# A change to a kernel

A Trainium2 kernel in Tile. Each change is traced through the code before it is run; then its result is given, and at the end why.

## The inputs

From the reference program:

~~~python
D_MODEL = 1024
BATCH = 1
SEQ = 512
DEPTH = 1
N_HEADS = 8
HEAD_DIM = 64
ATTN_WIDTH = N_HEADS * HEAD_DIM
MOBA_BLOCK = 256
MOBA_TOPK = 3
Q_BLOCK = 128
POOL_WINDOWS = (2, 4, 8, 16)
N_POOL_GROUPS = 4
POOL_WIDTH = D_MODEL // 2
POOL_GROUP = POOL_WIDTH // N_POOL_GROUPS
N_BUCKETS = 32
MAX_DISTANCE = 128
D_FF = 2816
CONV_WIDTH = 3
N_BRANCHES = 2
ALPHA = (2.0 * DEPTH) ** 0.25
BETA = (8.0 * DEPTH) ** -0.25
LN_EPS = 1e-5
IN_COLS = 3 * ATTN_WIDTH + POOL_WIDTH + N_BRANCHES * D_MODEL
NEG = -1e30
kernel_name = "hybrid_moba_pool_gated_deepnorm"
_drawn_inputs = setup_inputs
def setup_inputs(seed: int = 0) -> dict:
    key = jax.random.key(seed)
    ks = jax.random.split(key, 20)
    f32 = jnp.float32
    nrm = lambda k, shape, s: jax.random.normal(k, shape, f32) * s
    x = jax.random.normal(ks[0], (BATCH, SEQ, D_MODEL), f32)
    w_in = nrm(ks[1], (DEPTH, D_MODEL, IN_COLS), D_MODEL ** -0.5)
    col_scale = jnp.ones((IN_COLS,), f32).at[2 * ATTN_WIDTH:3 * ATTN_WIDTH].set(BETA)
    w_in = w_in * col_scale
    rel_bias = nrm(ks[2], (N_HEADS, N_BUCKETS), 0.5)
    w_pool_group = nrm(ks[3], (DEPTH, N_POOL_GROUPS, POOL_GROUP, POOL_GROUP), POOL_GROUP ** -0.5)
    pool_scale = 1.0 + nrm(ks[4], (DEPTH, POOL_WIDTH), 0.02)
    w_branch_attn = nrm(ks[5], (DEPTH, ATTN_WIDTH, D_MODEL), ATTN_WIDTH ** -0.5 * BETA)
    w_branch_pool = nrm(ks[6], (DEPTH, POOL_WIDTH, D_MODEL), POOL_WIDTH ** -0.5 * BETA)
    w_out = nrm(ks[7], (DEPTH, D_MODEL, D_MODEL), D_MODEL ** -0.5 * BETA)
    ln1_g = 1.0 + nrm(ks[8], (DEPTH, D_MODEL), 0.02)
    ln1_b = nrm(ks[9], (DEPTH, D_MODEL), 0.02)
    w_ffn_in = nrm(ks[10], (DEPTH, D_MODEL, 2 * D_FF), D_MODEL ** -0.5)
    conv_w = nrm(ks[11], (DEPTH, CONV_WIDTH, D_FF), CONV_WIDTH ** -0.5)
    conv_b = nrm(ks[12], (DEPTH, D_FF), 0.01)
    w_ffn_out = nrm(ks[13], (DEPTH, D_FF, D_MODEL), D_FF ** -0.5 * BETA)
    ln2_g = 1.0 + nrm(ks[14], (DEPTH, D_MODEL), 0.02)
    ln2_b = nrm(ks[15], (DEPTH, D_MODEL), 0.02)
    return {"x": x, "w_in": w_in, "rel_bias": rel_bias, "w_pool_group": w_pool_group,
            "pool_scale": pool_scale, "w_branch_attn": w_branch_attn, "w_branch_pool": w_branch_pool,
            "w_out": w_out, "ln1_g": ln1_g, "ln1_b": ln1_b, "w_ffn_in": w_ffn_in,
            "conv_w": conv_w, "conv_b": conv_b, "w_ffn_out": w_ffn_out,
            "ln2_g": ln2_g, "ln2_b": ln2_b}
def setup_inputs(seed=0):
    import zlib
    import numpy as np
    out = dict(_drawn_inputs(seed))
    spreads = {}
    factors = {'rel_bias': 8.0,
     'pool_scale': 25.232,
     'w_branch_attn': 3.195,
     'ln1_g': 2.857,
     'ln1_b': 2.706,
     'conv_b': 22.808,
     'ln2_g': 8.253,
     'ln2_b': 8.231}
    for name, (base, spread) in spreads.items():
        noise = np.random.default_rng([zlib.crc32(name.encode()), seed]).standard_normal(out[name].shape)
        drawn = base * np.exp(spread * noise) if base else spread * noise
        out[name] = __import__('jax').numpy.asarray(drawn.astype(out[name].dtype))
    for name, factor in factors.items():
        out[name] = (out[name] * factor).astype(out[name].dtype)
    return out
~~~

## The kernel

This version passes the check below. Parts that the changes do not touch are left out, as marked.

~~~python
import math
from contextlib import ExitStack
import concourse.bass as bass
import concourse.tile as tile
from concourse import mybir
from concourse._compat import with_exitstack
F32 = mybir.dt.float32
F32R = mybir.dt.float32r
AF = mybir.ActivationFunctionType
ALU = mybir.AluOpType
PSUM = bass.MemoryType.PSUM
P = 128
S = 512
D = 1024
KT = D // P
NT = S // P
H = 8
DH = 64
DFF = 2816
NF = DFF // P
POOL_WINDOWS = (2, 4, 8, 16)
N_BUCKETS = 32
MAX_DISTANCE = 128
ALPHA = 2.0 ** 0.25
EPS = 1e-5
NEG = -1e30
STRIP = 640
PAD = 16
LEAD = 3
RING = 5
SLOT = D + 64
BESIDE = 2
TMP = 7
PLAIN = (3, 2)
WARM = 7
RAW = 1
KH = NF // 2
TAIL = 8
GSEVEN = 1
BRANCH = (("z", 0), ("z", 1), ("z", 2), ("br", 6), ("o", 0), ("o", 1), ("o", 2), ("br", 7))
SEVEN = tuple(range(2, 19))
COVER = 4
AHEAD = {"A": 4, "X": 5, "D": 6}
EARLY = {("i", 1, "X"): 3, ("i", 1, "D"): 2, ("i", 2, "A"): 3, ("i", 2, "X"): 2, ("i", 2, "D"): 3}
SUMMED = (("i", 1),)
PRODUCTS = ("T3", "B11", "B21", "T1", "T2", "B22", "T4")
@with_exitstack
def layer_kernel(ctx: ExitStack, tc: tile.TileContext, xT, x, w_v, w_c, rel_bias, invcnt, w_group,
                 pscale, w_br, w_out, lnr, w_fi, convp, w_fo, out):
    nc = tc.nc
    const = ctx.enter_context(tc.tile_pool(name="const", bufs=1))
    wp = ctx.enter_context(tc.tile_pool(name="wp", bufs=1))
    edge = ctx.enter_context(tc.tile_pool(name="edge", bufs=1, side="right"))
    edge.tile([P, 8], F32, name="edge_t")
    actp = ExitStack()
    act = actp.enter_context(tc.tile_pool(name="act", bufs=1, side="right"))
    ps = ctx.enter_context(tc.tile_pool(name="ps", bufs=8, space=PSUM))
    dram = ctx.enter_context(tc.tile_pool(name="dram", bufs=1, space=bass.MemoryType.DRAM))
    def bank(name):
        return ps.tile([P, S], F32, tag="ps", name=name)
    def flip(v):
        (pst, pn), (_, n) = v.ap
        return bass.AP(tensor=v.tensor, offset=v.offset + P - 1, ap=[[pst, pn], [P, n // P], [-1, P]])
    def split(hi, lo, src, copy=None):
        if copy:
            copy(hi, src)
        else:
            state["hi"] = nc.scalar.activation(hi, src, AF.Copy)
        state["lo"] = nc.vector.tensor_tensor(lo, src, hi.bitcast(F32), op=ALU.subtract)
        return state["lo"]
# ... lines 71 to 73 left out
    at = {}
    pair_of = {}
    def add(key, *tiles):
        at[key] = len(chunks)
        chunks.extend(tiles)
    def add_seven(key, *two):
        pair_of[key] = two
        for q in "AXDY":
            add((*key, q), (key, q))
# ... lines 83 to 88 left out
    for n, j in fill:
        add((n, j), w_c[first[n] + j])
    for n, key in enumerate(BRANCH[:-1]):
        add(key, w_br[n])
    for f in range(GSEVEN, KT):
# ... lines 94 to 107 left out
    def slot(i, n, near=False):
        o = BESIDE if near else 0
        return tuple(wp.tile([P, SLOT], F32R, tag=f"w{q}", name=f"w{q}{i}", bufs=RING)[:, o:o + n]
                     for q in ("hi", "lo"))
    state = {"next": 0, "limit": WO0 - 1}
    def fetch(pool=None, early=None):
        i = state["next"]
        state["next"] = i + 1
        for q, ahead in AHEAD.items():
            while coming[q]:
# ... lines 118 to 122 left out
                with ExitStack() as held:
                    if (n, f, q) == ("i", 1, "X"):
                        held.enter_context(tc.issue_after(state["neg"].ins))
                    if (n, f, q) in (("i", 1, "D"), ("i", 2, "A"), ("i", 2, "X"), ("i", 2, "D")):
                        held.enter_context(tc.issue_after(state["plain"].ins))
                    if (n, f, q) == ("i", 2, "X"):
                        held.enter_context(tc.issue_after(state["sum"].ins))
# ... lines 130 to 135 left out
        raw = wp.tile([P, D], F32, tag="wraw", name=f"wraw{i}", bufs=3)
        if pool is None:
            hi, lo = slot(i, D, FI0 <= i < FI0 + COVER)
        else:
            hi = pool.tile([P, D], F32R, name=f"whi{i}")
            lo = pool.tile([P, D], F32R, name=f"wlo{i}")
        parts = 2 if early else 1
        for c in range(parts):
            sl = slice(c * (D // parts), (c + 1) * (D // parts))
            (nc.scalar if early else nc.sync).dma_start(raw[:, sl], chunks[i][:, sl])
            split(hi[:, sl], lo[:, sl], raw[:, sl])
# ... lines 147 to 153 left out
    def araw(f):
        return wp.tile([P, D], F32, tag="wraw", name=f"araw{f}", bufs=3)
    homes = {(n, "A"): araw for n in "igf"}
    def fetch_raw(key, q):
# ... lines 158 to 165 left out
        elif key in SUMMED:
            state["plain"] = nc.sync.dma_start(r[:, :S], u[:, :S])
        else:
            v = r.rearrange("p (a c) -> p a c", a=2)
            (pst, pn), (est, _) = u.ap
            state["plain"] = nc.sync.dma_start(
                v, bass.AP(tensor=u.tensor, offset=u.offset, ap=[[pst, pn], [0, 2], [est, S]]))
            state["acc"] = nc.gpsimd.dma_start(
                v, bass.AP(tensor=a.tensor, offset=a.offset, ap=[[pst, pn], [u.offset + S - a.offset, 2], [est, S]]),
                accum_op=ALU.add)
    def fetch_seven(i, key, q):
        n = S if q == "D" else D
        raw = raws[key, "A" if q == "Y" else q]
        if q == "X" and key in SUMMED:
            with tc.issue_after(state["Y"].ins):
                for c, o in ((slice(S, D), raws[key, "D"]), (slice(0, S), raws[key, "A"][:, :S])):
                    nc.vector.tensor_tensor(raw[:, c], raw[:, :S], o, op=ALU.add)
        if q == "Y":
            with ExitStack() as held:
                if key == ("f", COVER // 2):
                    held.enter_context(tc.issue_after(state["h"].ins))
                for c, o in ((slice(0, S), raws[key, "X"][:, S:]), (slice(S, D), raw[:, :S])):
                    nc.vector.tensor_tensor(raw[:, c], o, raw[:, c], op=ALU.add)
        hi, lo = slot(i, n, True)
# ... lines 190 to 194 left out
        return hi, lo
    def half(name, sl):
        return w_fo[int(name[1]) - 1, 2 - int(name[2])][:, sl]
    def piece(c):
        return slice(c * D, min((c + 1) * D, KH * S))
    def fetch_fo(i, name, c):
        sl = piece(c)
        n = sl.stop - sl.start
        step = {"T3": "=B11", "B11": "+B12", "T1": "+B22", "T2": "+B21", "T4": None}
        if name in step:
            raw = tw[:, sl]
        else:
            raw = wp.tile([P, D], F32, tag="wraw", name=f"wraw{i}", bufs=3)[:, :n]
            nc.sync.dma_start(raw, half(name, sl))
        hi, lo = slot(i, n)
        split(hi, lo, raw)
        then = step.get(name)
        if then and then[0] == "+":
            nc.gpsimd.dma_start(raw, half(then[1:], sl), accum_op=ALU.add)
        elif then:
            nc.sync.dma_start(raw, half(then[1:], sl))
        return hi, lo
    def weights(i):
        while state["next"] <= min(i + LEAD, state["limit"]):
            fetch()
        return ready[i]
    def mm3(out_, w, a, start, stop, pin=False, **kw):
        (wh, wl), (ah, al) = w, a
        ins = nc.tensor.matmul(out_, wh, ah, start=start, stop=False, **kw)
        if pin:
            tc.keep_in_program_order(ins)
        nc.tensor.matmul(out_, wh, al, start=False, stop=False, **kw)
        state["mm"] = nc.tensor.matmul(out_, wl, ah, start=False, stop=stop, **kw)
    def split3(v, a):
        return tuple(t.rearrange("p (a c) -> p a c", a=a) for t in v)
    t1, t2 = slice(0, 256), slice(256, 512)
    k1, k2 = slice(0, 4), slice(4, 8)
    parts = ("nT1", "T3", "nT2", "T4")
    def flush():
        if pending:
            pending.pop()()
    def t_form(n, tt, b11, b12, b21, b22, cut=True, c=slice(0, 256)):
        if n in ("nT1", "T3"):
            v, a = {"nT1": (b11, b11), "T3": (b12, b22)}[n]
            nc.vector.tensor_tensor(v, a, b12, op=ALU.subtract)
        else:
            v, a = {"nT2": (b22, b11), "T4": (b21, b22)}[n]
            nc.vector.scalar_tensor_tensor(v, a, -1.0, v, op0=ALU.mult, op1=ALU.subtract)
        if cut:
            split(*(t[:, :, c] for t in tt[n]), v)
        return v
    def s_mm(key, q, part, act_, b, start, pin=False):
        wh, wl = split3(weights(at[(*key, q)]), 4 if q == "D" else KT)
        for k in range(4):
            mm3(b, (wh[:, 4 * part + k, :], wl[:, 4 * part + k, :]), (act_[0][:, k, :], act_[1][:, k, :]),
                start and k == 0, k == 3, pin and k == 0, skip_group_check=not start)
    def seven_a(key, whole, y):
        ba, bc = (bank(f"s{q}{key[0]}{key[1]}") for q in "ac")
        s_mm(key, "A", 0, (whole[0][:, k1, t1], whole[1][:, k1, t1]), ba[:, 256:], True)
        nc.scalar.activation(y, ba[:, 256:], AF.Copy)
        s_mm(key, "A", 1, (whole[0][:, k2, t1], whole[1][:, k2, t1]), bc[:, :256], True)
        return ba, bc
    def seven(key, whole, tt, y, u, done, between=None, begun=None):
        ba, bc = begun or seven_a(key, whole, y)
        bb = bank(f"sb{key[0]}{key[1]}")
        chain, low, c11 = ba[:, 256:], bb[:, :256], bc[:, :256]
        def b_(k, t):
            return whole[0][:, k, t], whole[1][:, k, t]
        flush()
        s_mm(key, "X", 0, tt["T3"], low, True)
        state["low"] = nc.scalar.activation(u[:, t2], low, AF.Copy)
        s_mm(key, "Y", 0, tt["nT2"], chain, False)
        nc.scalar.activation(u[:, t1], chain, AF.Copy)
        s_mm(key, "D", 0, tt["T4"], low, False)
        nc.vector.tensor_tensor(u[:, t1], u[:, t1], low, op=ALU.add)
# ... lines 270 to 274 left out
        def close():
            s_mm(key, "Y", 1, b_(k2, t2), chain, False, between)
            done(ba, u)
        pending.append(close)
    xT_hi = act.tile([P, KT, S], F32R, tag="actT_hi", name="xT_hi")
    xT_lo = act.tile([P, KT, S], F32R, tag="actT_lo", name="xT_lo")
    keepp = ExitStack()
    keepz = keepp.enter_context(tc.tile_pool(name="keepz", bufs=1, reuse_waits="tile"))
    zT = keepz.tile([P, 4, S], F32, tag="zT", name="zT")
    quad = ExitStack()
    gq = quad.enter_context(tc.tile_pool(name="gq", bufs=1, side="right", reuse_waits="tile"))
    qraw = [gq.tile([P, D], F32, name=f"quad{n}") for n in range(4)]
    quads = [t.rearrange("p (k t) -> p k t", k=4) for t in qraw]
    gX, gD = gq.tile([P, D], F32, name="gX"), gq.tile([P, S], F32, name="gD")
    attn = ExitStack()
    av = attn.enter_context(tc.tile_pool(name="av", bufs=3, side="right", reuse_waits="tile"))
    strips = {}
    pooling = ExitStack()
    pb = pooling.enter_context(tc.tile_pool(name="pb", bufs=1, side="right", reuse_waits="tile"))
    wg = pb.tile([P, 4, P], F32, name="wg")
    phase = ExitStack()
    pw = phase.enter_context(tc.tile_pool(name="pw", bufs=1, reuse_waits="tile"))
    ti = {n: tuple(pw.tile([P, 4, 256], F32R, name=f"i{n}_{q}") for q in ("hi", "lo")) for n in parts}
    xr = [pw.tile([P, 4, S], F32, name=f"xr{n}") for n in range(2)]
    eps_t = const.tile([P, 1], F32, name="eps_t")
    nc.gpsimd.memset(eps_t, EPS)
    dummy = const.tile([P, 1], F32, name="dummy")
    nc.scalar.activation(dummy, eps_t, AF.Copy)
    wb_ = bank("warm_ps")
    for i in range(WARM):
        nc.tensor.matmul(wb_, *(nc.const_aps.tensor(1.0, [P, n], mybir.dt.bfloat16) for n in (P, S)),
                         start=True, stop=True)
    def load_x(kt, xk, c=slice(0, S), copy=None):
        state["x"] = nc.sync.dma_start(xk[:, c], xT[kt * P:(kt + 1) * P, c])
        state["xlo"] = split(xT_hi[:, kt, c], xT_lo[:, kt, c], xk[:, c], copy)
    for kt in range(KT):
        xk = xr[kt // 4][:, kt % 4, :]
        if kt == 0:
            load_x(kt, xk, slice(0, 256), nc.vector.tensor_copy)
            fetch(early=lambda: load_x(kt, xk, slice(256, 512), nc.vector.tensor_copy))
        else:
            load_x(kt, xk)
# ... lines 317 to 320 left out
    rel = const.tile([H, N_BUCKETS], F32, name="rel")
    nc.sync.dma_start(rel, rel_bias)
    cinv = const.tile([P, PAD], F32, name="cinv")
    nc.sync.dma_start(cinv, bass.AP(tensor=invcnt.tensor, offset=invcnt.offset, ap=[[0, P], [1, PAD]]))
    psc = const.tile([P, 4], F32, name="psc")
    nc.sync.dma_start(psc, pscale)
    cvp = const.tile([P, NF, 4], F32, name="cvp")
    nc.sync.dma_start(cvp, convp)
    ident = const.tile([P, P], F32, name="ident")
    nc.gpsimd.memset(ident, 1.0)
    nc.gpsimd.affine_select(ident, ident, pattern=[[-1, P]], base=0, channel_multiplier=1,
                            compare_op=ALU.is_equal, fill=0.0)
    nc.sync.dma_start(wg, w_group)
    behind.close()
    F_d = dram.tile([H, STRIP], F32, name="F_d")
    def load_strip(h):
        strips[h] = av.tile([P, S], F32, tag="strip", name=f"strip{h}", bufs=4)
        nc.gpsimd.dma_start(strips[h], bass.AP(tensor=F_d.tensor, offset=F_d.offset + h * STRIP,
                                               ap=[[1, P], [1, S]]))
    def make_table():
        F_sb = av.tile([P, S], F32, tag="strip", name="F_sb", bufs=4)
        (pst, pn), _ = rel.ap
        runs, lo_ = _bucket_runs(), 0
        while runs:
            b, n = runs.pop(0)
            step = 0
            if n == 1:
                while runs and runs[0] == [b + n, 1]:
                    step, n = -1, n + 1
                    runs.pop(0)
            at_ = rel.offset + b - step * (n - 1)
            nc.vector.tensor_copy(F_sb[:H, S - lo_ - n:S - lo_],
                                  bass.AP(tensor=rel.tensor, offset=at_, ap=[[pst, pn], [step, n]]))
            lo_ += n
        return F_sb
    def write_table(F_sb):
        nc.gpsimd.dma_start(F_d[:, :S], F_sb[:H, :])
    def write_end():
        neg = av.tile([P, S], F32, tag="strip", name="neg", bufs=4)
        nc.vector.memset(neg[:H, :STRIP - S], NEG)
        state["neg"] = nc.sync.dma_start(F_d[:, S:], neg[:H, :STRIP - S])
    state["limit"] = 3
    vv = av.tile([P, NT, H * DH], F32, name="vv", bufs=1)
    bs = [bank(f"v{j}") for j in range(NT)]
    for kt in range(KT):
        wh, wl = split3(weights(kt // 2), 2)
        wh, wl = wh[:, kt % 2, :], wl[:, kt % 2, :]
        xs_ = [(xT_hi[:, kt, j * P:(j + 1) * P], xT_lo[:, kt, j * P:(j + 1) * P]) for j in range(NT)]
        last = kt == KT - 1
        if last:
            for j in range(NT):
                mm3(bs[j], xs_[j], (wh, wl), False, True)
                nc.scalar.activation(vv[:, j, :], bs[j], AF.Copy)
        else:
            whole = RAW if kt == 0 else 0
            for j in range(whole):
                ins = nc.tensor.matmul(bs[j], xr[0][:, 0, j * P:(j + 1) * P], state["w0"], start=True, stop=False)
                tc.keep_in_program_order(ins)
            for n, (a, b) in enumerate(((0, 0), (1, 0), (0, 1))):
                for j in range(whole, NT):
                    ins = nc.tensor.matmul(bs[j], xs_[j][a], (wh, wl)[b], start=kt == 0 and n == 0, stop=False)
                    if kt == 0:
                        tc.keep_in_program_order(ins)
    gslot = {}
    dif = {}
    QK = {}
    def split_heads(p, *behind):
        qh, ql, kh, kl = QK[p] = [av.tile([P, S], F32R, tag=t, name=f"{t}_{p}", bufs=1)
                                  for t in ("qh", "ql", "kh", "kl")]
        with ExitStack() as held:
            for ins in behind:
                held.enter_context(tc.issue_after(ins.ins))
            for hi, lo, raw, scale in ((kh, kl, raw_k[p], -1.0), (flip(qh), flip(ql), raw_q[p], DH ** -0.5)):
                nc.scalar.activation(hi, raw, AF.Copy, scale=scale)
                nc.vector.scalar_tensor_tensor(lo, raw, scale, hi.bitcast(F32), op0=ALU.mult, op1=ALU.subtract)
    sums = {}
    def pool_sum(j, b, sign=1.0, eng=None):
        eng = eng or nc.gpsimd
        w = POOL_WINDOWS[j]
        pt = pb.tile([P, PAD + S], F32, tag="tmp", name=f"pt{j}", bufs=TMP)
        nc.gpsimd.memset(pt[:, :PAD], 0.0)
        state["pt"] = nc.scalar.activation(pt[:, PAD:], b, AF.Copy, scale=sign)
        cur, sh = pt, 1
        while sh < w:
            nxt = pb.tile([P, PAD + S], F32, tag="tmp", name=f"pw{j}_{sh}", bufs=TMP)
# ... lines 406 to 408 left out
        sums[j] = pt, cur
    def pool_dif(j, *behind):
        w = POOL_WINDOWS[j]
        pt, cur = sums.pop(j)
        with ExitStack() as held:
            for ins in behind:
                held.enter_context(tc.issue_after(ins.ins))
            d, x_ = cur[:, PAD:], pt[:, PAD:]
            nc.vector.tensor_tensor(d[:, :w - 1], d[:, :w - 1], cinv[:, :w - 1], op=ALU.mult)
            nc.vector.scalar_tensor_tensor(d[:, w - 1:], d[:, w - 1:], 1.0 / w, x_[:, w - 1:], op0=ALU.mult,
                                           op1=ALU.subtract)
            nc.vector.tensor_tensor(d[:, :w - 1], d[:, :w - 1], x_[:, :w - 1], op=ALU.subtract)
            dif[j] = d
    def pool_out(j):
        b = bank(f"zb{j}")
        nc.tensor.matmul(b, wg[:, j, :], dif[j], start=True, stop=True)
        nc.scalar.activation(zT[:, j, :], b, AF.Copy, scale=psc[:, j:j + 1])
    def in_tile(kind, j):
        wh, wl = split3(weights(at[kind, j]), KT)
        b = bank(f"{kind}{j}")
        for kt in range(KT):
            mm3(b, (wh[:, kt, :], wl[:, kt, :]), (xT_hi[:, kt, :], xT_lo[:, kt, :]), kt == 0, kt == KT - 1)
        if kind == "p":
            return b
        else:
            gslot[j] = gates[:, len(gslot), :]
            nc.scalar.activation(gslot[j], b, AF.Copy)
    blocks = [xr[k][:, :, t] for k in range(2) for t in (t1, t2)]
    with tc.issue_after(state["xlo"].ins):
        formed = [t_form(parts[0], ti, *blocks, cut=False)]
    formed += [t_form(n, ti, *blocks, cut=False) for n in parts[1:3]]
    for n in range(2):
        split(*ti[parts[n]], formed[n])
    state["limit"] = at["i", 0, "A"]
    with tc.issue_after(state["lo"].ins), tc.issue_after(state["hi"].ins):
        fetch()
    formed.append(t_form(parts[3], ti, *blocks, cut=False))
    for n in range(2, 4):
        split(*ti[parts[n]], formed[n])
# ... lines 448 to 462 left out
    def heads_done(p, ba):
        raw_q[p] = qraw[p][:, :S]
        state["copy"] = nc.scalar.activation(raw_q[p], ba, AF.Copy)
    Ps = {}
    nms = {}
    exps = {}
    PTs = {}
    copies = {}
    offs = [0, P, 3 * P, 6 * P]
    def scores(p, between=None):
        two = (2 * p, 2 * p + 1)
        dst = {}
        for h in two:
            if h + 2 < H:
                load_strip(h + 2)
            b01 = bank(f"sc{h}_01")
            dst[h] = [b01[:, :2 * P], b01[:, 2 * P:], bank(f"sc{h}_2")[:, :3 * P], bank(f"sc{h}_3")]
        qh, ql, kh, kl = QK[p]
        for i in range(NT):
            if between and i == NT - 1:
                between()
            n = max(2, i + 1) * P
            q = slice(i * P, (i + 1) * P)
            for m, (a, b) in enumerate(((ql, kh), (qh, kl), (qh, kh))):
                for e, h in enumerate(two):
                    own = slice(e * DH, (e + 1) * DH)
                    with ExitStack() as held:
                        if between and not (e or m or i):
                            held.enter_context(tc.issue_after(state["mm"].ins))
                        ins = nc.tensor.matmul(dst[h][i], a[own, q], b[own, :n], start=m == 0, stop=m == 2)
                    if e or m or i:
                        tc.keep_in_program_order(ins)
        for h in two:
            maxima(h, dst[h], state["add"] if between else None)
    def maxima(h, dst, behind):
        pp = aw.tile([P, 10 * P], F32, tag="pp", name=f"pp{h}")
        nm = aw.tile([P, NT], F32, tag="nm", name=f"nm{h}")
        rs = aw.tile([P, NT], F32, tag="rs", name=f"rs{h}")
        for i in range(NT):
            n = (i + 1) * P
            with ExitStack() as held:
                if behind and i == 2:
                    held.enter_context(tc.issue_after(behind.ins))
                nc.vector.tensor_tensor_reduce(out=pp[:, offs[i]:offs[i] + n], in0=dst[i][:, :n],
                                               in1=strips[h][:, S - n:], scale=1.0, scalar=-3.0e38,
                                               op0=ALU.add, op1=ALU.max, accum_out=nm[:, i:i + 1])
        nms[h] = nc.vector.tensor_scalar(nm, nm, -1.0, None, op0=ALU.mult)
        Ps[h] = pp, nm, rs
    def softmax(h):
        pp, nm, rs = Ps[h]
        for i in range(NT):
            n = (i + 1) * P
            exps[h] = nc.scalar.activation(pp[:, offs[i]:offs[i] + n], pp[:, offs[i]:offs[i] + n], AF.Exp,
                                           bias=nm[:, i:i + 1], accum_out=rs[:, i:i + 1])
    def normalize(h):
        pp, nm, rs = Ps[h]
        with ExitStack() as held:
            if h > 1:
                held.enter_context(tc.issue_after(copies[(h & ~1) - 2][1].ins))
            nc.vector.reciprocal(rs, rs)
        for i in range(NT):
            n = (i + 1) * P
            state["norm"] = nc.gpsimd.tensor_scalar(pp[:, offs[i]:offs[i] + n], pp[:, offs[i]:offs[i] + n], rs[:, i:i + 1], 1.0,
                                    op0=ALU.mult, op1=ALU.mult)
    begun = {}
    def own(n):
        return xr[1][:, 2, n % 2 * 256:n % 2 * 256 + 256]
    def begin(n):
        begun[n] = seven_a(("i", n), (xT_hi, xT_lo), own(n))
        flush()
    for n in range(1 + pairs):
        if n == 0:
            u, done = xr[1][:, 3, :], lambda ba, u: pool_sum(0, ba)
        else:
            u = raw_k[n - 1] = qraw[n - 1][:, S:]
            done = lambda ba, u, p=n - 1: heads_done(p, ba)
        seven(("i", n), (xT_hi, xT_lo), ti, own(n), u, done, begun=begun.get(n))
        if n == 0:
            behind_sum.close()
            pool_dif(PLAIN[0], state["Y"])
            pool_sum(PLAIN[1], second)
            with tc.issue_after(state["acc"].ins):
                write_table(table)
        elif n == 1:
            pool_out(PLAIN[0])
            pool_dif(PLAIN[1], state["add"])
            pool_dif(0, state["add"])
            pool_sum(1, xr[1][:, 3, :], -1.0)
            add1 = state["add"]
        elif n == 2:
            pool_out(PLAIN[1])
            pool_dif(1, add1)
            with tc.issue_after(state["acc"].ins):
                load_strip(0)
                load_strip(1)
            split_heads(0, state["add"], state["copy"])
        elif n == 3:
            pool_out(0)
            pool_out(1)
            pooling.close()
            aw = attn.enter_context(tc.tile_pool(name="aw", bufs=4, side="right", reuse_waits="tile"))
            scores(0, lambda: begin(pairs))
            split_heads(1)
    phase.close()
    keep = keepp.enter_context(tc.tile_pool(name="keep", bufs=1, reuse_waits="tile"))
    gates = keep.tile([P, H, S], F32, name="gates")
    oT_lo = keep.tile([P, 4, S], F32R, name="oT_lo")
    zT_hi = keep.tile([P, 4, S], F32R, name="zT_hi")
    zT_lo = keep.tile([P, 4, S], F32R, name="zT_lo")
    ap = attn.enter_context(tc.tile_pool(name="ap", bufs=2, reuse_waits="tile"))
    toff = {0: 0, 1: S, 3: S + 3 * P, 2: 2 * S}
    def trans(h):
        pp = Ps[h][0]
        PT = ap.tile([P, 10 * P], F32, tag="PT", name=f"PT{h}")
        bk = [bank(f"tr{h}_{n}") for n in range(3)]
        for kb in (0, 1, 3, 2):
            o = toff[kb]
            for i in range(kb, NT):
                c = o + (i - kb) * P
                nc.tensor.transpose(bk[c // S][:, c % S:c % S + P], pp[:, offs[i] + kb * P:offs[i] + (kb + 1) * P],
                                    ident)
        one = nc.scalar.activation(PT[:, :S], flip(bk[0]), AF.Copy)
        with ExitStack() as held:
            if h + 2 < H:
                held.enter_context(tc.issue_after(nms[h + 2].ins))
            nc.vector.tensor_copy(PT[:, S:2 * S], flip(bk[1]))
            copies[h] = one, nc.vector.tensor_copy(PT[:, 2 * S:], flip(bk[2][:, :2 * P]))
        PTs[h] = PT
    def pv(p, behind=False):
        b = bank(f"ob{p}")
        late_first = (2, 3, 1, 0)
        for kb in late_first:
            n = (NT - kb) * P
            for e in (1, 0):
                h = 2 * p + e
                state["pv"] = nc.tensor.matmul(b[e * DH:(e + 1) * DH, kb * P:], vv[:, kb, h * DH:(h + 1) * DH],
                                 PTs[h][:, toff[kb]:toff[kb] + n], start=kb == late_first[0],
                                 stop=kb == late_first[-1], skip_group_check=True)
                if behind:
                    tc.keep_in_program_order(state["pv"])
        split(oT_hi[:, p, :], oT_lo[:, p, :], b)
        state["o"] = state["hi"], state["lo"]
    branch = {}
    def br_mm(f, br, b=None, ks=range(4), pin=False):
        key, o = (("br", f), 4 * br) if f >= 6 else (("oz"[br], f // 2), f % 2 * 4)
        wh, wl = split3(weights(at[key]), KT)
        b = b or bank(f"br{f}_{br}")
        for k in ks:
            src = (zT_hi[:, k, :], zT_lo[:, k, :]) if br else (oT_hi[:, k, :], oT_lo[:, k, :])
            mm3(b, (wh[:, o + k, :], wl[:, o + k, :]), src, k == 0, k == 3, pin and k == ks[0])
        return b
    def early_fetch(h, limit):
        state["limit"] = limit
        n = min(h + 3 - h % 2, H - 1)
        with ExitStack() as held:
            for ins in (nms[n], exps[n], *copies.get(h, copies.get(h - 1, ()))):
                held.enter_context(tc.issue_after(ins.ins))
            weights(limit)
    def early_branch(f):
        t = branch[f, 1] = gates[:, 2 * GSEVEN + f, :]
        nc.vector.tensor_copy(t, br_mm(f, 1))
    with tc.issue_after(state["low"].ins):
        softmax(0)
    normalize(0)
    with tc.issue_after(exps[0].ins):
        flush()
    softmax(1)
    normalize(1)
    for h in range(H):
        pair, late = divmod(h, 2)
        if not late and h + 2 < H:
            scores(pair + 1)
            if h:
                pv(pair - 1, True)
            if h + 4 < H:
                split_heads(pair + 2, nms[h + 3])
            for n in range(2):
                softmax(h + 2 + n)
        if fill:
            state["limit"] = at["z", 0]
            in_tile(*fill.pop(0))
        elif h < H - 1:
            early_fetch(h, at["z", 0] + h // 2)
            early_branch(h - 2 * GSEVEN)
        with ExitStack() as held:
            if h and not late:
                if h + 2 >= H:
                    pv(pair - 1)
                held.enter_context(tc.issue_after(state["pv"].ins))
            trans(h)
        if not late and h + 2 < H:
            for n in range(2):
                normalize(h + 2 + n)
        if h in (3, 5):
            i = h // 2 - 1
            tc.keep_in_program_order(nc.sync.dma_start(
                out[i * P:(i + 1) * P, :], bass.AP(tensor=lnr.tensor, offset=lnr.offset + 3 * D, ap=[[0, P], [1, D]])))
        if h == 0:
            with tc.issue_after(nms[2].ins), tc.issue_after(exps[0].ins):
                for k in range(4):
                    split(zT_hi[:, k, :], zT_lo[:, k, :], zT[:, k, :])
            oT_hi = keepz.tile([P, 4, S], F32R, tag="zT", name="oT_hi")
        if h == 5:
            with tc.issue_after(state["norm"].ins):
                for n, (k, t) in enumerate(((k1, t1), (k1, t2), (k2, t1), (k2, t2))):
                    nc.gpsimd.dma_start(quads[n], xT[k.start * P:k.stop * P, t].rearrange("(k p) t -> p k t", p=P))
                homes["g", "X"], homes["g", "D"] = lambda f: gX, lambda f: gD
# ... lines 670 to 680 left out
    bp = bra.enter_context(tc.tile_pool(name="bp", bufs=1, reuse_waits="tile"))
    more = bp.tile([P, 7, S], F32, name="more")
    product = bp.tile([P, S], F32, name="product")
    second = bp.tile([P, D], F32, name="second")
# ... lines 685 to 688 left out
    gx = quad.enter_context(tc.tile_pool(name="gx", bufs=1, reuse_waits="tile"))
    tg = {"nT1": tuple(gx.tile([P, 4, 256], F32R, name=f"gnT1_{q}") for q in ("hi", "lo"))}
    gx.tile([P, 256], F32, name="gx_gap")
    for n in parts[1:]:
        tg[n] = tuple(gx.tile([P, 4, 256], F32R, name=f"g{n}_{q}") for q in ("hi", "lo"))
    state["limit"] = at["o", 2]
    with tc.issue_after(copies[H - 1][0].ins), tc.issue_after(copies[H - 1][1].ins):
        weights(state["limit"])
    state["limit"] = WO0 - 1
    mts = {}
    def merged(f, a, b):
        nc.gpsimd.tensor_tensor(a, b, a, op=ALU.add)
        mts[f] = a
    unused = [more[:, n, :] for n in range(7)]
    forms = list(parts)
    order = [(6, 1), (6, 0)] + [(f, 0) for f in range(6)]
    for n, (f, br) in enumerate(order):
        if f < GSEVEN:
            with tc.issue_after(state["o"][0].ins):
# ... lines 708 to 713 left out
        else:
            t = branch[f, br] = unused.pop(0)
            nc.scalar.activation(t, b, AF.Copy)
        if n and forms:
            with tc.issue_after(state["o"][1].ins):
# ... lines 719 to 726 left out
    def gate_done(f, ba, u):
        if f < KT - 1:
            for br, v, scale in ((0, ba, 1.0), (1, u, -1.0)):
                nc.scalar.activation(v, v, AF.Sigmoid, scale=scale)
                nc.vector.tensor_tensor(branch[f, br], branch[f, br], v, op=ALU.mult)
            merged(f, branch[f, 0], branch[f, 1])
            unused.append(branch[f, 1])
        else:
            for br, v, scale in ((0, ba, 1.0), (1, u, -1.0)):
                gslot[8 * br + f] = unused.pop(0)
                nc.scalar.activation(gslot[8 * br + f], v, AF.Sigmoid, scale=scale)
    last_bank = []
    def first_half():
        last_bank.append(br_mm(KT - 1, 1, None, range(2), True))
    for f in range(GSEVEN, KT):
        if f == KT - 1:
            state["limit"] = WO0 + RING - 1
        own = slice(f % 2 * 256, f % 2 * 256 + 256)
        seven(("g", f), (xT_hi, xT_lo), tg, product[:, own], qraw[0][:, f % 2 * S:(f % 2 + 1) * S],
              lambda ba, u, f=f: gate_done(f, ba, u), first_half if f == KT - 1 else None)
    bz = br_mm(f, 1, last_bank[0], range(2, 4), True)
    flush()
    quad.close()
    ext = actp.enter_context(tc.tile_pool(name="ext", bufs=1, side="right"))
    mx_hi = act.tile([P, KT, S], F32R, tag="actT_hi", name="mx_hi")
    mx_lo = act.tile([P, KT, S], F32R, tag="actT_lo", name="mx_lo")
# ... lines 753 to 760 left out
    hw = ctx.enter_context(tc.tile_pool(name="hw", bufs=1, reuse_waits="tile"))
    xs = hw.tile([P, NT, D], F32, name="xs")
    for i in range(NT):
        nc.gpsimd.dma_start(xs[:, i, :], x[i * P:(i + 1) * P, :])
    def ln_rows(r):
        t = hw.tile([P, 2, D], F32, tag="lnb", name=f"lnb{r}")
        nc.gpsimd.dma_start(t, bass.AP(tensor=lnr.tensor, offset=lnr.offset + r * D, ap=[[0, P], [D, 2], [1, D]]))
        nc.gpsimd.tensor_scalar(t[:, 0, :], t[:, 0, :], -0.5, None, op0=ALU.mult)
        return t
    lnb = ln_rows(0)
    ypool = ctx.enter_context(tc.tile_pool(name="ypool", bufs=1, reuse_waits="tile"))
    ytiles = [ypool.tile([P, S], F32, name=f"y{j}") for j in range(2)]
    hp = ExitStack()
    hTp = hp.enter_context(tc.tile_pool(name="hTp", bufs=1, reuse_waits="tile"))
    hT_hi = hTp.tile([P, KT, S], F32R, name="hT_hi")
    hT_lo = hTp.tile([P, KT, S], F32R, name="hT_lo")
    hr = ExitStack()
    hraw = hr.enter_context(tc.tile_pool(name="hr", bufs=1, reuse_waits="tile")).tile([P, KT, S], F32, name="hraw")
    st = const.tile([P, NT, 4, 6], F32, name="st")
    mv = const.tile([P, NT, 2], F32, name="mv")
    rstd = const.tile([P, NT, 2], F32, name="rstd")
    def add_residual(i, c0, c1, b):
        sl = xs[:, i, c0:c1]
        nc.vector.scalar_tensor_tensor(sl, sl, ALPHA, b, op0=ALU.mult, op1=ALU.add)
        for q in range(c0 // 256, c1 // 256):
            nc.vector.bn_stats(st[:, i, q, :], xs[:, i, q * 256:(q + 1) * 256])
    def moments(i):
        mu, var = mv[:, i, 0:1], mv[:, i, 1:2]
        nc.vector.bn_aggr(mv[:, i, :], st[:, i].rearrange("p a b -> p (a b)"))
        nc.scalar.activation(rstd[:, i, 0:1], var, AF.Sqrt, bias=eps_t)
        shifted = st[:, i, 0, 0:1]
        nc.vector.tensor_scalar(shifted, var, EPS, None, op0=ALU.add)
        return mu, shifted
    def invert(i, var, pin=lambda ins: ins):
        r, t = rstd[:, i, 0:1], rstd[:, i, 1:2]
        pin(nc.vector.reciprocal(r, r))
        pin(nc.vector.scalar_tensor_tensor(t, r, var, r, op0=ALU.mult, op1=ALU.mult))
        pin(nc.vector.scalar_tensor_tensor(t, t, 3.0, r, op0=ALU.subtract, op1=ALU.mult))
        return t
    def centre(i, c, mu, src=None):
        return nc.vector.scalar_tensor_tensor(xs[:, i, c], xs[:, i, c] if src is None else src, mu, lnb[:, 0, c],
                                              op0=ALU.subtract, op1=ALU.mult)
    def rescale(i, c, r):
        return nc.vector.scalar_tensor_tensor(xs[:, i, c], xs[:, i, c], r, lnb[:, 1, c], op0=ALU.mult, op1=ALU.add)
    left, right, most, rest = (slice(a, b) for a, b in ((0, 512), (512, D), (512, 768), (768, D)))
    def scale_out(i):
        mu, var = moments(i)
        centre(i, slice(0, D), mu)
        r = invert(i, var)
        nc.scalar.activation(xs[:, i, :], xs[:, i, :], AF.Copy, scale=r)
        nc.gpsimd.dma_start(out[i * P:(i + 1) * P, :], xs[:, i, :], accum_op=ALU.add)
    def share_out(i):
        mu, var = moments(i)
        centre(i, slice(0, D), mu)
        r = invert(i, var)
        nc.scalar.activation(xs[:, i, right], xs[:, i, right], AF.Copy, scale=r)
        rescale(i, left, r)
        nc.gpsimd.tensor_tensor(xs[:, i, right], xs[:, i, right], lnb[:, 1, right], op=ALU.add)
    def finish(i, b):
        pin = tc.keep_in_program_order
        pin(nc.vector.bn_stats(st[:, i, 3, :], b))
        mu, var = moments(i)
# ... lines 823 to 831 left out
    def ln1_vec(i, wb):
        for n in range(2):
            add_residual(i, n * 512, (n + 1) * 512, wb[n])
        mu, var = moments(i)
        for c in (left, right):
            centre(i, c, mu)
        r = invert(i, var)
        for c in (left, right):
            state["ln"] = rescale(i, c, r)
    def ln1_T(i):
        for n in range(2):
            b = bank(f"ht{i}_{n}")
            for k in range(4):
                kt = 4 * n + k
                nc.tensor.transpose(b[:, k * P:(k + 1) * P], xs[:, i, kt * P:(kt + 1) * P], ident)
            b = b.rearrange("p (a c) -> p a c", a=4)
            split(hT_hi[:, 4 * n:4 * n + 4, i * P:(i + 1) * P], hT_lo[:, 4 * n:4 * n + 4, i * P:(i + 1) * P], b)
            nc.scalar.activation(hraw[:, 4 * n:4 * n + 4, i * P:(i + 1) * P], b, AF.Copy)
    def wo_mm(wb, i, k):
        wh, wl = ready[WO0 + k]
        t = slice(i * P, (i + 1) * P)
        for n in range(2):
            c = slice(n * 512, (n + 1) * 512)
            mm3(wb[n], (mx_hi[:, k, t], mx_lo[:, k, t]), (wh[:, c], wl[:, c]), k == 0, k == KT - 1)
    wb = {i: [bank(f"wo{i}_{n}") for n in range(2)] for i in range(2)}
    for k in range(KT):
        while state["next"] < min(WO0 + KT, WO0 + k + 1 + LEAD):
            fetch(ext if state["next"] >= WO0 + RING else None)
        for i in range(2):
            wo_mm(wb[i], i, k)
# ... lines 862 to 876 left out
    def fi_mm(j, b, t):
        wh, wl = split3(weights(at["f", j // 2, "au"[j % 2]]), KT)
        for kt in range(KT):
            mm3(b[:, t], (wh[:, kt, :], wl[:, kt, :]), (hT_hi[:, kt, t], hT_lo[:, kt, t]), kt == 0, kt == KT - 1)
    def gated(j, a, u, sign=None):
        y = ytiles[j % 2]
        nc.scalar.activation(y, a, AF.Identity, bias=cvp[:, j, 3:4], scale=cvp[:, j, 2:3])
        nc.vector.scalar_tensor_tensor(y[:, 1:], a[:, :S - 1], cvp[:, j, 1:2], y[:, 1:], op0=ALU.mult, op1=ALU.add)
        nc.vector.scalar_tensor_tensor(y[:, 2:], a[:, :S - 2], cvp[:, j, 0:1], y[:, 2:], op0=ALU.mult, op1=ALU.add)
        nc.scalar.activation(y, y, AF.Gelu)
        if sign:
            nc.vector.scalar_tensor_tensor(fT[:, j, :], y, sign, u, op0=ALU.mult, op1=ALU.mult)
        else:
            nc.vector.tensor_tensor(fT[:, j, :], y, u, op=ALU.mult)
    def side(kh, c, t):
        return fT[:, kh * KH + c.start:kh * KH + c.stop, t]
    def side_split(n, c, src):
        split(sd[n][0][:, c, :], sd[n][1][:, c, :], src)
    def rd(c):
        return rb if c.start == 8 else ra[:, c, :]
    actp.close()
    fw = ctx.enter_context(tc.tile_pool(name="fw", bufs=1, side="right", reuse_waits="tile"))
    fT = fw.tile([P, NF, S], F32, name="fT")
    spp = ExitStack()
    sp = spp.enter_context(tc.tile_pool(name="sp", bufs=1, side="right", reuse_waits="tile"))
    tt = {n: tuple(sp.tile([P, 4, 256], F32R, name=f"{n}_{q}") for q in ("hi", "lo"))
          for n in ("nT1", "T3", "nT2", "T4")}
    NC = (KH + 1) // 2
    cuts = [slice(k, min(k + 4, KH)) for k in range(0, KH, 4)]
    tail = {COVER // 2 + n: NF - 3 * (n + 1) for n in range(4)}
    def x_home(f):
        if f in tail:
            return fT[:, tail[f]:tail[f] + 2, :].rearrange("p a c -> p (a c)")
        return xu.tile([P, D], F32, tag="xraw", name=f"xraw{f}", bufs=2)
    def d_home(f):
        return fT[:, tail[f] + 2, :] if f in tail else xu.tile([P, S], F32, tag="draw", name=f"draw{f}", bufs=2)
# ... lines 913 to 917 left out
    def first(f):
        n = min(tail.values()) - 1
        return fT[:, n, f % 2 * 256:f % 2 * 256 + 256]
    def forms(i):
        c = slice(i % 2 * P, i % 2 * P + P)
        a, b = (slice(o + c.start, o + c.stop) for o in (0, 256))
        for n in parts:
            t_form(n, tt, *(hraw[:, k, t] for k in (k1, k2) for t in (a, b)), c=c)
# ... lines 926 to 948 left out
    xu = xus.enter_context(tc.tile_pool(name="xu", bufs=1, reuse_waits="tile"))
    last = max(SEVEN)
    for f in SEVEN:
        y = first(f) if f in tail else xu.tile([P, 256], F32, tag="p1", name=f"p1f{f}", bufs=2)
# ... lines 953 to 955 left out
    for f in range(last + 1, NF):
        for j in range(2 * f, 2 * f + 2):
            hb[j] = bank(f"fi{j}")
            fi_mm(j, hb[j], slice(0, S))
            if pending:
                pending.pop()()
                xus.close()
                spp.close()
                sq = ctx.enter_context(tc.tile_pool(name="sq", bufs=1, side="right", reuse_waits="tile"))
                tw = sq.tile([P, KH * S], F32, name="tw")
                sd = [tuple(sq.tile([P, KH, 256], F32R, name=f"sd0_{q}") for q in ("hi", "lo"))]
                rb = sq.tile([P, 3, 256], F32, name="rb")
                ra = hw.tile([P, 8, 256], F32, tag="lnb", name="ra")
                pieces = list(range(NC))
                early = list(cuts)
            for n in pieces[:2]:
                c = piece(pieces.pop(0))
                nc.sync.dma_start(tw[:, c], half("B22", c))
                nc.gpsimd.dma_start(tw[:, c], half("B12", c), accum_op=ALU.add)
        gated(f, hb[2 * f], hb[2 * f + 1])
        for c in early[:1 + (f == last + 1 and NF - last <= len(cuts))]:
            early.pop(0)
            nc.vector.tensor_tensor(rd(c), side(0, c, t1), side(0, c, t2), op=ALU.subtract)
            side_split(0, c, rd(c))
            spread.append(c)
        for c in list(spread):
            if f >= KH + c.stop - 1 and (f > last + 1):
                spread.remove(c)
                nc.vector.tensor_tensor(side(0, c, t2), side(1, c, t2), side(0, c, t2), op=ALU.subtract)
# ... lines 985 to 989 left out
    fp = ctx.enter_context(tc.tile_pool(name="fp", bufs=1, reuse_waits="tile"))
    sd.append(tuple(fp.tile([P, KH, 256], F32R, name=f"sd1_{q}") for q in ("hi", "lo")))
    def prep_b22(c):
        nc.vector.scalar_tensor_tensor(rd(c), rd(c), -1.0, side(1, c, t1), op0=ALU.mult, op1=ALU.subtract)
        side_split(1, c, rd(c))
    prep = [lambda c: side_split(1, c, side(0, c, t1)),
# ... lines 996 to 999 left out
            lambda c: side_split(0, c, side(1, c, t2)),
            None]
    def operands(n, i, k):
        wh, wl = ready[FO0 + n * NC + k // 2]
        o = (k % 2) * S
        t = slice(i * P, (i + 1) * P)
        h, l = sd[n % 2]
        return (h[:, k, t], l[:, k, t]), wh[:, o:o + S], wl[:, o:o + S]
    def fo_mm(n, b, i, k, start, stop, c=slice(0, S), skip=False):
        a, wh, wl = operands(n, i, k)
        mm3(b, a, (wh[:, c], wl[:, c]), start, stop, skip_group_check=skip)
    def product(n, bs, start=True):
        for k in range(KH):
            if k % 2 == 0:
                weights(FO0 + n * NC + k // 2)
            if prep[n] and k % 4 == 1:
                prep[n](cuts[k // 4])
            for i in range(2):
                fo_mm(n, bs[i], i, k, start and k == 0, k == KH - 1, skip=not start)
    def gather(i, c0, c1, b, sign, first, last):
        sl = xs[:, i, c0:c1]
        if first:
            nc.vector.scalar_tensor_tensor(sl, sl, ALPHA, b, op0=ALU.mult,
                                           op1=ALU.add if sign > 0 else ALU.subtract)
        else:
            nc.vector.tensor_tensor(sl, sl, b, op=ALU.add if sign > 0 else ALU.subtract)
        if last:
            for q in range(c0 // 256, c1 // 256):
                nc.vector.bn_stats(st[:, i, q, :], xs[:, i, q * 256:(q + 1) * 256])
    def gather_all(bs, *parts):
        for i in range(2):
            for row, col, sign, first, last in parts:
                gather(2 * row + i, col * S, (col + 1) * S, bs[i], sign, first, last)
    def store(i):
        for eng, cs in ((nc.sync, left), (nc.scalar, right)):
            eng.dma_start(out[i * P:(i + 1) * P, cs], xs[:, i, cs])
# ... lines 1036 to 1058 left out
    def last_mm(k, c):
        fo_mm(6, cut[c], 1, k, k == 0 and not c, k == KH - 1, slice(c * 256, (c + 1) * 256), c > 0)
    kc = KH - TAIL
    for k in range(KH):
# ... lines 1063 to 1077 left out
def _bucket_runs():
    b = _bucket_of_dist()
    runs = []
    for v in b:
        if runs and runs[-1][0] == v:
            runs[-1][1] += 1
        else:
            runs.append([int(v), 1])
    return runs
def _bucket_of_dist():
    import numpy as np
    n = np.arange(S)
    max_exact = N_BUCKETS // 2
    nf = np.maximum(n, 1).astype(np.float64)
    large = max_exact + np.floor(np.log(nf / max_exact) / math.log(MAX_DISTANCE / max_exact)
                                 * (N_BUCKETS - max_exact) + 1e-9).astype(np.int64)
    return np.where(n < max_exact, n, np.minimum(large, N_BUCKETS - 1))
def kernel(x, w_in, rel_bias, w_pool_group, pool_scale, w_branch_attn, w_branch_pool, w_out, ln1_g, ln1_b,
# ... lines 1096 to 1102 left out
    def cols(w):
        k, n = w.shape
        return c(w.reshape(k // P, P, n // P, P).transpose(2, 1, 0, 3)).reshape(n // P, P, k)
    def branches(*two):
        w = cols(np.concatenate(two, axis=0)).reshape(KT, P, 2, D // 2)
        half = {"o": 0, "z": 1}
        tiles = [w[j].reshape(P, D) if n == "br" else np.concatenate([w[2 * j + e, :, half[n]] for e in range(2)], axis=1)
                 for n, j in BRANCH]
        return c(np.stack(tiles))
# ... lines 1112 to 1132 left out
    args = {n: nc.dram_tensor(f"in_{n}", a.shape, mybir.dt.from_np(a.dtype), kind="ExternalInput").ap()
            for n, a in arrays.items()}
    out = nc.dram_tensor("out_0", (S, D), F32, kind="ExternalOutput").ap()
# ... lines 1136 to 1140 left out
~~~

## The check

Each version is built for the chip and then run in the instruction-level simulator with its race detector on. The run must end, and the outputs must be finite and agree with the reference within bounds. A version can fail by a data race, a semaphore race, a deadlock, NaN or inf, wrong values, a read of memory that it has not written, or a refusal by the build. The simulator fills memory that was never written with NaN and refuses most reads of bytes that still belong to an earlier tile. Tile gives a tile its slot at its first write; tiles of one tag take their slots in the order in which the code first writes them, while other ready work may be reordered; a deadlock over slots is found when the kernel is built.

## Change 1, to the kernel above

~~~diff
--- before.py
+++ after.py
@@ -575,18 +575,28 @@
         pp = Ps[h][0]
         PT = ap.tile([P, 10 * P], F32, tag="PT", name=f"PT{h}")
         bk = [bank(f"tr{h}_{n}") for n in range(3)]
-        for kb in (0, 1, 3, 2):
-            o = toff[kb]
-            for i in range(kb, NT):
-                c = o + (i - kb) * P
-                nc.tensor.transpose(bk[c // S][:, c % S:c % S + P], pp[:, offs[i] + kb * P:offs[i] + (kb + 1) * P],
-                                    ident)
-        one = nc.scalar.activation(PT[:, :S], flip(bk[0]), AF.Copy)
+        blocks = [(toff[kb] + (i - kb) * P, offs[i] + kb * P) for kb in (0, 1, 3, 2) for i in range(kb, NT)]
+        tiled, plain = blocks[:8], blocks[8:]
+        for n, (c, o) in enumerate(plain):
+            ins = nc.tensor.transpose(bk[2][:, n * P:(n + 1) * P], pp[:, o:o + P], ident)
+            if n:
+                tc.keep_in_program_order(ins)
+        for n, (c, o) in enumerate(tiled):
+            for e in range(2):
+                half = slice(e * DH, (e + 1) * DH)
+                tc.keep_in_program_order(nc.tensor.transpose(bk[e][:, n * DH:(n + 1) * DH], pp[half, o:o + P],
+                                                             ident[half, half]))
+        def halves(e):
+            (pst, pn), _ = bk[e].ap
+            back = bass.AP(tensor=bk[e].tensor, offset=bk[e].offset + DH - 1, ap=[[pst, pn], [DH, 8], [-1, DH]])
+            to = PT[:, :8 * P].rearrange("p (b q) -> p b q", q=P)[:, :, (1 - e) * DH:(2 - e) * DH]
+            return to, back
+        one = nc.scalar.activation(*halves(0), AF.Copy)
         with ExitStack() as held:
             if h + 2 < H:
                 held.enter_context(tc.issue_after(nms[h + 2].ins))
-            nc.vector.tensor_copy(PT[:, S:2 * S], flip(bk[1]))
-            copies[h] = one, nc.vector.tensor_copy(PT[:, 2 * S:], flip(bk[2][:, :2 * P]))
+            nc.vector.tensor_copy(PT[:, 8 * P:], flip(bk[2][:, :2 * P]))
+            copies[h] = one, nc.vector.tensor_copy(*halves(1))
         PTs[h] = PT
     def pv(p, behind=False):
         b = bank(f"ob{p}")
~~~

### Trace

1. The diff is one hunk inside `trans(h)`.
- The nested transpose loop becomes a list `blocks` of (PT column, pp column), cut into `tiled` (8) and `plain` (2).
- `plain`: two full 128×128 transposes into `bk[2]`.
- `tiled`: each block becomes two transposes of 64 partitions, `pp[half, o:o + P]` with `ident[half, half]`, into `bk[e][:, n*64:(n+1)*64]`.
- `halves(e)`: a reversed 3-D read of `bk[e]` and a strided write into `PT[:, :1024]`.
- The three evacuation copies are re-pointed, and `copies[h]` keeps two entries. The tags `ps` (3 banks per call) and `PT` are unchanged.

2. `blocks` by hand, with `toff = {0:0, 1:512, 3:896, 2:1024}` and `offs = [0,128,384,768]`.
- kb=0, i=0..3: (0,0), (128,128), (256,384), (384,768).
- kb=1, i=1..3: (512,256), (640,512), (768,896).
- kb=3, i=3: (896,1152).
- kb=2, i=2,3: (1024,640), (1152,1024).

The count is 4+3+1+2 = 10, which matches `10 * P`. In `tiled`, entry n has c = 128n for n = 0..7, so using n in place of c loses nothing. In `plain`, c = 1024 + 128n. The highest read is pp columns 1152..1280, the last block of the tile.

3. Are the pp columns that are read written first? Row block i is written by `maxima` at `pp[:, offs[i]:offs[i] + n]`, with n = (i+1)·128. That gives 0..128, 128..384, 384..768 and 768..1280, on all 128 partitions. `softmax` and `normalize` then rewrite them in place. Every o in step 2 is the same o the old loop formed, and the two halves together read partitions 0..127.

4. The `plain` part: is it the old `bk[2]`? The old code had c//S = 2 and c%S = 0 or 128. The new code writes `bk[2][:, 0:128]` from pp column 640 and `bk[2][:, 128:256]` from column 1024. The copy `PT[:, 8 * P:]` is columns 1024..1280, equal to the old `PT[:, 2 * S:]`, and still reads `flip(bk[2][:, :2 * P])`. Contents and destination match.

5. Shapes of the tiled transposes. The input is [64 partitions, 128 columns], so its transpose is [128 partitions, 64 columns]. The output `bk[e][:, n*64:(n+1)*64]` is [128, 64]. The identity `ident[half, half]` is [64, 64], a diagonal block of `ident`, and so itself an identity. For n = 0, 3 and 7 the columns are 0..64, 192..256 and 448..512. Eight blocks fill the 512 fp32 columns of one bank exactly, so `halves(e)` reads no unwritten column.

6. Is the tile position legal for e = 1? The Trainium skill, "TensorE: Matmul & The Clock Gate", states that the row position must match where both operands start in SBUF, and the column position where the output starts in PSUM, at 0/32/64/96. For e = 1, `pp[64:128, ...]` and `ident[64:128, 64:128]` both start at partition 64, and the output starts at partition 0. For e = 0 all three start at 0. Both meet the stated rule. All operands are fp32, so the PSUM write is of a 4-byte type. Whether transpose mode carries a further limit on row tiles, the Trainium skill does not say. That point stays open and is carried to the last step.

7. Do different row tiles write one bank at once? The Trainium skill, "PSUM — Partial Sum Buffer", warns that two TensorE writes from different row tiles into one bank and quadrant collide. Rows 0..63 write only `bk[0]` and rows 64..127 only `bk[1]`. These are two live tiles of tag `ps`, so two banks. Writes within `bk[e]` all come from the same row tile. The full-row transposes write `bk[2]`, a third bank. `bk[0]` first, `bk[1]` next and alternating puts neighbouring instructions in different banks on every trip n = 0..7.

8. Bank reuse across calls: could a tiled write meet an earlier tile's writes in the same slot? A slot passes on only after its release, which depends on all accessors of the old tile, the evacuating copy included. That copy waits on the old TensorE writes. The same chain protects the next user of `bk[0]` and `bk[1]`, such as `pv` or `in_tile`.

9. Written bits: eight transposes share a bank. Each writes disjoint columns once and nothing accumulates onto them. Clearing the bits leaves the data of earlier blocks in place, as the same page states.

10. Values of `halves(e)`. The old result was PT[key, 128b + j] = pp[127 − j, o_b + key], since `flip` reverses each 128-block. In the new code, bk[e][key, 64b + m] = pp[64e + m, o_b + key]. `back` at (b, t) reads offset 63 + 64b − t, so m = 63 − t. `to` at (b, t) is column 128b + 64(1−e) + t.
- e = 0: j = 64 + t, the wanted row is 63 − t, and the row read is 63 − t.
- e = 1: j = t, the wanted row is 127 − t, and the row read is 64 + 63 − t = 127 − t.

Both agree. Bounds: the lowest offset is 0 (b=0, t=63) and the highest is 511 (b=7, t=0). Both sides have shape [128, 8, 64]. The two halves cover `PT[:, :1024]` once each.

11. Evacuation engines. ScalarE reads only `bk[0]`. VectorE reads `bk[2]` and then `bk[1]`. No bank has two reading engines. ScalarE and VectorE now write interleaved 256-byte runs of `PT[:, :1024]`. The bytes are disjoint, and if Tile sees the ranges as overlapping it orders them, which costs time only. `pv` reads `PTs[h][:, toff[kb]:toff[kb] + n]`, which now depends on both copies for kb = 0, 1, 3, through tracked tile reads.

12. Can the new pins form a cycle? The first transpose is unpinned. It takes the `issue_after(state["pv"].ins)` edge for even h > 0, and that edge points back to an earlier instruction. The other 17 are kept behind it. Their inputs, pp after `normalize(h)` and `ident`, come from code traced earlier. The first writes now come in the order `bk[2]`, `bk[0]`, `bk[1]`, which is the order of the code. The number of banks held is still three. Their release needs the ScalarE copy and the VectorE copies behind `nms[h + 2]`, and `scores(pair + 1)` produces `nms[h + 2]` before `trans(h)` is traced. For h = 6 and 7 that edge is absent. A possible ordering of the VectorE write to `PT` behind `one` also points backwards.

13. Users of `copies`. `normalize` uses `copies[...][1]`, still the last VectorE copy. `early_fetch` and the block after the loop use both entries, one ScalarE and one VectorE as before. The removed middle copy had no handle, and no wait goes with it. The local names `half` and `plain` shadow nothing used inside `trans`. No SBUF or PSUM space is added.

14. Weighing. No fault follows from the printed lines: values match (steps 4, 10), and every read byte is written (steps 3, 5). The riskiest new access is the pair of concurrent row-tile transposes, closed by the destination `bk[e][:, n * DH:(n + 1) * DH]`, which gives each row tile its own bank. The remaining risks, in the order met, are a build refusal of the 64-row transpose (step 6) and a slot deadlock from the added pins (step 12), and neither is shown. The version is expected to pass.

Verdict before the run: it passes the check (chance of passing: 77 in 100).

### Result

The version passed the check. It also gave the right result on a Trainium2 chip.

## Why change 1 passed

A near version failed with a data race:

~~~text
PsumBankConflict: PSUM bank conflict (core 0): PE WRITE(tr0_1_1242) and the earlier PE WRITE(tr0_1_1242) both use PSUM bank 3, partitions 0-31, and nothing orders them: the earlier instruction is PE instruction #658 and engine PE is only synchronized with PE instructions through #615. PSUM collision: two Tensor Engine matmuls from different row tiles (stationary operands at SBUF partitions 64 and 0, tiling mode 64x128) write the same PSUM bank quadrant (partitions 0-127 and 0-127) without ordering. The PE array runs different row tiles of one tiling mode concurrently; on trn2 this is NRT error 1004 (PSUM_COLLISION) at 4 or more fp32 columns per matmul and silently wrong sums at 1-2 columns.
[cut]
~~~

From that version to this one:

~~~diff
--- before.py
+++ after.py
@@ -576,25 +576,26 @@
         PT = ap.tile([P, 10 * P], F32, tag="PT", name=f"PT{h}")
         bk = [bank(f"tr{h}_{n}") for n in range(3)]
-        blocks = {n: [] for n in range(3)}
-        for kb in (0, 1, 3, 2):
-            for i in range(kb, NT):
-                c = toff[kb] + (i - kb) * P
-                blocks[c // S].append((c % S, offs[i] + kb * P))
-        rows = [(n, blk) for n in range(3) for blk in blocks[n]]
-        late = [(n, blk) for n, a, b in ((1, 0, 3), (2, 0, 2), (0, 0, 4), (1, 3, 4)) for blk in blocks[n][a:b]]
-        ins = None
-        for two in zip(rows, late):
-            for e, (n, (c, o)) in enumerate(two):
-                own_ = slice(e * DH, (e + 1) * DH)
-                ins, last = nc.tensor.transpose(bk[n][:, c + e * DH:c + (e + 1) * DH], pp[own_, o:o + P],
-                                                ident[own_, own_]), ins
-                if last:
-                    tc.keep_in_program_order(ins)
-        one = nc.scalar.activation(PT[:, :S], flip(bk[0]), AF.Copy)
+        blocks = [(toff[kb] + (i - kb) * P, offs[i] + kb * P) for kb in (0, 1, 3, 2) for i in range(kb, NT)]
+        tiled, plain = blocks[:8], blocks[8:]
+        for n, (c, o) in enumerate(plain):
+            ins = nc.tensor.transpose(bk[2][:, n * P:(n + 1) * P], pp[:, o:o + P], ident)
+            if n:
+                tc.keep_in_program_order(ins)
+        for n, (c, o) in enumerate(tiled):
+            for e in range(2):
+                half = slice(e * DH, (e + 1) * DH)
+                tc.keep_in_program_order(nc.tensor.transpose(bk[e][:, n * DH:(n + 1) * DH], pp[half, o:o + P],
+                                                             ident[half, half]))
+        def halves(e):
+            (pst, pn), _ = bk[e].ap
+            back = bass.AP(tensor=bk[e].tensor, offset=bk[e].offset + DH - 1, ap=[[pst, pn], [DH, 8], [-1, DH]])
+            to = PT[:, :8 * P].rearrange("p (b q) -> p b q", q=P)[:, :, (1 - e) * DH:(2 - e) * DH]
+            return to, back
+        one = nc.scalar.activation(*halves(0), AF.Copy)
         with ExitStack() as held:
             if h + 2 < H:
                 held.enter_context(tc.issue_after(nms[h + 2].ins))
-            nc.vector.tensor_copy(PT[:, S:2 * S], flip(bk[1]))
-            copies[h] = one, nc.vector.tensor_copy(PT[:, 2 * S:], flip(bk[2][:, :2 * P]))
+            nc.vector.tensor_copy(PT[:, 8 * P:], flip(bk[2][:, :2 * P]))
+            copies[h] = one, nc.vector.tensor_copy(*halves(1))
         PTs[h] = PT
     def pv(p, behind=False):
~~~

The easiest place to break was the pair of 64-row transposes. Their operands start at partitions 0 and 64, so they are different row tiles. The rule is in the Trainium skill, "PSUM — Partial Sum Buffer": TensorE writes from different row tiles must not reach one bank at the same time, and software has to synchronise them. The message agrees.

The line that keeps it right is the destination `bk[e][:, n * DH:(n + 1) * DH]`. Rows 0..63 write only `bk[0]` and rows 64..127 write only `bk[1]`, eight blocks of 64 columns filling 512. `halves(e)` then restores the old layout of `PT`.

The near version wrote `bk[n][:, c + e * DH:c + (e + 1) * DH]`, so both row tiles wrote all three banks, kept apart only by the staggering of `rows` against `late`. For `tr0_1`, the partition-64 tile writes three blocks on trips 0..2 and one on trip 9; the partition-0 tile writes four on trips 4..7. The message names such a pair: both `WRITE(tr0_1_1242)`, operands at partitions 64 and 0. It does not say which of these writes the earlier one, #658, is; engine PE was synchronised only through #615. `keep_in_program_order` fixed issue order there and did not prevent the conflict. In the original kernel the transposes use all 128 rows, so no row tiles were involved.

The trace in hindsight. Step 7 decided it: "Rows 0..63 write only `bk[0]` and rows 64..127 only `bk[1]`", the very point on which the near version failed. Steps 2 and 10 recount correctly: 10 blocks, c = 128n for the eight in `tiled`, offsets 0 to 511.

The result settles both open doubts. The build accepts the 64-row transpose left open in step 6, and the pins of step 12 form no slot deadlock. The right result on the chip also supports the legality of that transpose and of the strided copies in `halves(e)`. In step 13, the use of both `copies` entries is printed; no step rested on left-out lines.

To carry over. When a change splits full-array matmuls or transposes into row tiles, list for each PSUM bank quadrant which row tiles of one tiling mode write it, and check that each bank quadrant has one such row tile or a real wait or an explicit drain between them. Pinned issue order or a few instructions of distance is not such a wait.
